# A change to a kernel

A Trainium2 kernel in raw Bass. Each change is traced through the code before it is run; then its result is given, and at the end why.

## The inputs

From the reference program:

~~~python
D_MODEL = 1024
BATCH = 1
SEQ = 256
DEPTH = 1
MIX_WIDTH = D_MODEL
POOL_WIDTH = MIX_WIDTH // 2
POOL_WINDOWS = (2, 4, 8, 16)
N_POOL_GROUPS = len(POOL_WINDOWS)
POOL_GROUP_DIM = POOL_WIDTH // N_POOL_GROUPS
ATTN_WIDTH = MIX_WIDTH - POOL_WIDTH
HEAD_DIM = 64
N_ATTN_HEADS = ATTN_WIDTH // HEAD_DIM
DILATED_BRANCHES = ((128, 1), (512, 4), (2048, 16))
ATTN_BLOCK = 128
IN_WIDTH = POOL_WIDTH + 3 * ATTN_WIDTH
N_REL_BUCKETS = 32
REL_MAX_EXACT = N_REL_BUCKETS // 2
REL_MAX_DISTANCE = 2048
N_EXPERTS = 32
TOP_K = 4
D_EXPERT = D_MODEL
SWIGLU_LIMIT = 7.0
SWIGLU_ALPHA = 1.702
MOE_BLOCK = 128
PLE_DIM = 256
NORM_EPS = 1e-6
NEG_INF = -1e30
DEPTH_2 = 2
N_A_LAYERS = DEPTH_2 // 2
N_B_LAYERS = DEPTH_2 - N_A_LAYERS
LRU_WIDTH = D_MODEL
LRU_HEADS = 8
LRU_BLOCK = LRU_WIDTH // LRU_HEADS
CONV_WIDTH = 4
LRU_C = 8.0
ATTN_HEADS = 16
ATTN_HEAD_DIM = 64
ATTN_WIDTH_2 = ATTN_HEADS * ATTN_HEAD_DIM
Q_BLOCK = 128
PEER_HEADS = 8
PEER_NKEYS = 128
PEER_TOPK = 16
PEER_QDIM = 256
def setup_inputs(seed=0):
    out = dict(first_inputs(seed))
    for name, value in second_inputs(seed + 1).items():
        if name != "x":
            out[name + "_2"] = value
    return out
def setup_inputs(seed=0):
    import zlib
    import numpy as np
    out = dict(_drawn_inputs(seed))
    spreads = {}
    factors = {'b_gate_up': 8.0,
     'b_down': 8.0,
     'g_ple': 6.614,
     'norm_mix_2': 5.139,
     'a_b_r_2': 8.0,
     'a_b_i_2': 8.0,
     'kv_norm_2': 14.609,
     'norm_ffn_2': 35.966,
     'norm_ple_2': 64.0,
     'final_norm_2': 8.045}
    for name, (base, spread) in spreads.items():
        noise = np.random.default_rng([zlib.crc32(name.encode()), seed]).standard_normal(out[name].shape)
        drawn = base * np.exp(spread * noise) if base else spread * noise
        out[name] = __import__('jax').numpy.asarray(drawn.astype(out[name].dtype))
    for name, factor in factors.items():
        out[name] = (out[name] * factor).astype(out[name].dtype)
    return out
~~~

## The kernel

This version passes the check below. Parts that the changes do not touch are left out, as marked.

~~~python
from contextlib import ExitStack
import numpy as np
import concourse.bass as bass
import concourse.mybir as mybir
F32 = mybir.dt.float32
F32R = mybir.dt.float32r
BF16 = mybir.dt.bfloat16
I32 = mybir.dt.int32
U32 = mybir.dt.uint32
ACT = mybir.ActivationFunctionType
ALU = mybir.AluOpType
AX_X = mybir.AxisListType.X
P = 128
T = 256
D = 1024
DT = D // P
TT = T // P
W = DT * T
BANK = 512
EPS = 1e-6
# ... lines 21 to 27 left out
EXPERTS, TOP_K = 32, 4
CAP = 64
# ... lines 30 to 38 left out
PH, PTOP, PKEYS = 8, 16, 128
ROWS, MORE_ROWS, MORE_AT = 8, 1, 168
ROW = 2 * D
UNITS = TT * PH
PICKS = UNITS * PTOP
SHARE = 2
SHARES = PTOP // SHARE
PHASES = 2 * TT
PHASE = PH * PTOP
TICKS = PHASE // SHARE
DIAGS = 8
SIDE = P // 2
LAST_MERGE = 56
BIG = 16 * ROW
ADD, PROJ, SQUARE, SCALE, TURN, GAIN, GATE, SIGMOID, GATED = 0, 0, 0, 1, 1, 2, 2, 6, 7
SQUARE2, SCALE2, TURN2, GAIN2 = 7, 8, 8, 9
KEY, VALUE, KEY_COPY, KEY_TURN, KEY_KEEP, VALUE_KEEP = 9, 13, 13, 14, 15, 17
QUERY, QUERY_COPY, QUERY_TURN, QUERY_KEEP = 17, 21, 21, 22
HEADS, GROUP, GROUPS = 22, 4, HEADS2 // 4
SOFT, LOGS, MASKED, SUMS, ARGUE, EXPS, CAUSAL, WEIGH, KEEP = 1, 2, 3, 3, 5, 5, 6, 6, 7
# ... lines 59 to 65 stand in the diff
MERGED_BEFORE = 8
SECOND_CHOICE = {0: 1, 1: 2, 3: 3}
THIRD_ASK, THIRD_COPY, THIRD_SCORE = (3, 4), 4, 5
ADD_NEXT, SQUARE_NEXT, SUM_NEXT, ROOT_NEXT, NORM_NEXT = 2, 3, 5, 6, 7
FIRST_NEXT, NEXT_CHUNKS, NEXT_COPY, ASK_HERE, ASK_NEXT = 8, 2, 12, 15, 23
# ... lines 71 to 78 left out
EARLY, RESIDENT = 16, 11
AHEAD = (EARLY, RESIDENT)
SCRATCH = 4096
C_IDENT, C_ONES, C_TRIU, C_NTRI, C_NONES, C_IOTA = (P * k for k in range(6))
# ... lines 83 to 105 left out
def plan():
    first, n = {}, 0
# ... lines 108 to 115 left out
        first[name] = n
        n += chunks
    return first
def ring_plan(first):
    begin, end = first["proj_0"], first["late"] + DT - 2
# ... lines 121 to 124 left out
def row_buffer(k):
    return k % ROWS if k < MORE_AT else (k - MORE_AT + ROWS) % (ROWS + MORE_ROWS)
ROW_COUNT = []
for _k in range(PHASES * PHASE):
    ROW_COUNT.append(sum(row_buffer(m) == row_buffer(_k) for m in range(_k + 1)))
def chosen(f, t):
    if f == 0:
        return [FIRST_CHOICES[t]] if t in FIRST_CHOICES else []
    now = [(PH * f + 2 + j // 4, j % 4) for j in range(24) if int(1.75 * j) == t]
    if f < PHASES - 1 and CHOOSE <= t < CHOOSE + 8:
        now.append((PH * (f + 1) + (t - CHOOSE) // 4, (t - CHOOSE) % 4))
# ... lines 136 to 141 stand in the diff
    def __init__(self, eng, sem):
        self.eng, self.sem, self.n, self.turns = eng, sem, 0, 0
    def mark(self, ins):
        ins.then_inc(self.sem, 1)
        self.n += 1
        return self.n
    def wait(self, n=None):
        self.eng.wait_ge(self.sem, self.turns + (self.n if n is None else n))
    def link(self, ins):
        self.mark(ins)
        self.wait()
    def enter(self, turn, per, begin=0):
# ... lines 154 to 157 left out
def program(nc, io, out):
    first = plan()
    slot, slot_loads, freed_by = ring_plan(first)
    with ExitStack() as ctx:
# ... lines 162 to 173 left out
        eps = sb("eps", [P, 2])
# ... lines 175 to 177 left out
        ps = ctx.enter_context(nc.psum_tensor("ps", [P, 8, BANK], F32))
        toeplitz = nc.dram_tensor("toeplitz", (HEADS1, P, SPAN), F32, kind="Internal").ap()
        bias_rows = nc.dram_tensor("bias_rows", (HEADS1, SPAN), F32, kind="Internal").ap()
        ident, ones = con[:, C_IDENT:C_IDENT + P], con[:, C_ONES:C_ONES + P]
        triu, ntri = con[:, C_TRIU:C_TRIU + P], con[:, C_NTRI:C_NTRI + P]
        nones, iota = con[:, C_NONES:C_NONES + P], con[:, C_IOTA:C_IOTA + P]
        def col(name, k=0):
            a, n = PARAMS[name]
            return par[:, a + k:a + k + 1]
        def tile(buf, c, n=T):
# ... lines 188 to 194 left out
        attn_loaded, bias_loaded = sem("attn_loaded"), sem("bias_loaded")
        x_ready, h_ready = sem("x_ready"), sem("h_ready")
        sq_ready, ss_done, rms_ready = sem("sq_ready"), sem("ss_done"), sem("rms_ready")
        eps_ready, p_loaded = sem("eps_ready"), sem("p_loaded")
# ... lines 199 to 212 left out
        S = {n: sem(n) for n in names}
# ... lines 214 to 216 left out
        kept_loaded = sem("kept_loaded")
        a_out_loaded, a_out_used = [sem(f"a_out_loaded{k}") for k in range(2)], sem("a_out_used")
        rows_loaded = [sem(f"rows_loaded{k}") for k in range(ROWS + MORE_ROWS)]
# ... lines 220 to 265 left out
        at = lambda a, n: big[:, CHAIN + a:CHAIN + a + n]
        xk, hd, hd2 = hT, xT[:, 0:D], xT[:, D:2 * D]
        k2, v2, q2 = at(0, 2 * D), at(2 * D, 2 * D), hd
        scr, gatebuf = at(4 * D, D), at(5 * D, D)
# ... lines 270 to 272 left out
        late = [at(k * D, D) for k in range(4)]
        g_arg, g_rest = (small[:, 3456 + SHARE * k:3456 + SHARE * (k + 1)] for k in range(2))
        ss, rt, rr = (small[:, 3400 + 16 * k:3416 + 16 * k] for k in range(3))
        PLE, LRU, FINAL, FFN = 0, 2, 4, 6
# ... lines 277 to 298 left out
        p_sum, p_rec, p_nmax = (small[:, 960 + k * UNITS:960 + (k + 1) * UNITS] for k in range(3))
        r_tok, r_neg = small[:, 1008:1009], small[:, 1009:1010]
        cv = small[:, 1024:1024 + PICKS]
        rows_at = small[:, 1280:1280 + PICKS].bitcast(U32)
        dots, acts, coef = (small[:, 1536 + k * PICKS:1536 + (k + 1) * PICKS] for k in range(3))
        diag_at = small[:, 2304:2304 + DIAGS * SIDE]
        fold = small[:, 2816:2816 + SIDE]
        def rows(n):
            b = row_buffer(n)
            if b < ROWS:
                return big[:, b * ROW:(b + 1) * ROW]
            return ring[:, CHAIN_RING:RING, :].rearrange("p k d -> p (k d)")
        def diagonal(n):
            return diag_at[:, n % DIAGS * SIDE:(n % DIAGS + 1) * SIDE]
        def sides_of_rows():
            return slice(0, SIDE), slice(SIDE, P)
        def merged(f):
            return MERGED_BEFORE + f + 1
        def tok_bank(f):
            return (6, 0, 2, 0)[f]
        def out_bank(f):
            return (2, 4, 6, 4)[f]
        def pair_a(q):
            return (2, 0, 2, 2)[q]
        def pair_b(q):
            return (6, 4, 6, 6)[q]
        def update(q, i):
            return (0, 3, 6, 8)[q] + i
        def turn_no(q, i):
            return (0, 3, 6, 7)[q] + i
        def gains_before(q, i):
            return (0, 16, 32, 36)[q] + (0, 4, 12)[i]
        w_router = small[:, 3520:3520 + DT * EXPERTS]
        w_down_bias, w_first_proj = spare[0:EXPERTS, 0:D], [tile(spare, 1 + c, D) for c in range(2)]
# ... lines 333 to 344 left out
        def _(sync):
# ... lines 346 to 457 left out
                    sync.wait_ge(S["tile_done"], 1)
# ... lines 459 to 475 left out
            sync.wait_ge(w_used, first["proj_1"] + 2)
            sync.dma_start(pT[:, :], io["p2"][1]).then_inc(p_loaded, 16)
            sync.wait_ge(w_used, first["keys1_1"] + 1)
            for k in range(2 + DT):
                w = (io["ple_w_proj"] if k < 2 else io["ple_w_gate"])[1]
                c = k if k < 2 else k - 2
                if k < len(late):
                    sync.dma_start(late[k], w[c * P:(c + 1) * P, :]).then_inc(kept_loaded, 16)
                else:
                    load(first["late"] + k - len(late), w[c * P:(c + 1) * P, :])
# ... lines 486 to 492 stand in the diff
        @block.tensor
        def _(pe):
            def chunk(n):
                pe.wait_ge(w_loaded[slot[n]], 16 * slot_loads[n])
                return ring[:, slot[n], :]
# ... lines 498 to 590 left out
            def finish_bank(b):
                for c in range(5, DT):
                    pe.wait_ge(S["mix_ready"], 4 + (c - 4) + 1)
                    w = chunk(first["w_out"] + c)
                    for e in (2 * b, 2 * b + 1):
                        last = pe.matmul(half(0, e), w[:, e * P:(e + 1) * P], msrc(c), start=False, stop=(c == DT - 1),
                                         skip_group_check=True)
# ... lines 598 to 802 left out
                        last.then_inc(S["tile_done"], 1)
# ... lines 804 to 818 left out
                pe.wait_ge(S["sq_tile"], 2 * j + 2)
# ... lines 820 to 845 left out
            def out_tile(tt, cs):
                for c in cs:
                    pe.wait_ge(S["gated_ready"], tt * DT + c + 1)
                    pe.wait_ge(a_out_loaded[c // 6], (96, 32)[c // 6])
                    for e in range(DT):
                        last = pe.matmul(ps[:, OUT_TILE_BANK[tt] + e // 4, (e % 4) * P:(e % 4 + 1) * P], a_out[c][:, e * P:(e + 1) * P],
                                         tile(mT, c)[:, tt * P:(tt + 1) * P], start=(c == 0 and e % 4 == 0),
                                         stop=(c == DT - 1), skip_group_check=True)
                    if tt:
                        last.then_inc(a_out_used, 1)
                    elif c == DT - 1:
                        last.then_inc(S["tile_done"], 1)
            def second_branch(cs):
                if cs[0] == 0:
# ... lines 860 to 876 stand in the diff
                        w = ple_chunk(2 + c) if seg == "ple_" else chunk(first[f"{seg}{q}"] + c)
                        for z in range(2):
                            last = pe.matmul(ps[:, bank + z, :], src[:, blocks(c)], w[:, z * BANK:(z + 1) * BANK],
                                             start=(c == 0), stop=(c == DT - 1), skip_group_check=True)
                        last.then_inc(ple_used if seg == "ple_" else w_used, 1)
                def key_value(z, src, bank, cs):
                    for c in cs:
                        k = z * DT + c
                        if k < AHEAD[q]:
                            pe.wait_ge(kept_loaded, 16 * EARLY)
# ... lines 887 to 893 left out
                        last.then_inc(w_used if k >= AHEAD[q] else S["kept_used"], 1)
                def turned(src, bank):
                    for c in range(DT):
                        last = pe.transpose(ps[:, bank + c // 4, blocks(c % 4)], src[:, blocks(c)], ident)
                    return last
                def turn(i, bank):
                    pe.wait_ge(S["hs_ready"], turn_no(q, i) + 1)
                    turned(scr, bank).then_inc(S["h_turned"], 1)
                def gained(i, act_ops, dve_ops):
                    pe.wait_ge(S["hd_act"], gains_before(q, i) + act_ops)
                    pe.wait_ge(S["hd_dve"], gains_before(q, i) + dve_ops)
                def two(at_tick):
                    return range(2 * (t - at_tick), 2 * (t - at_tick) + 2) if at_tick <= t < at_tick + 4 else ()
                def project(tile_):
                    for c in range(2):
                        w = ple_chunk(c)
                        for z in range(2):
                            last = pe.matmul(ps[:, B + z, :], tile(pT, c)[:, blocks(tile_)], w[:, z * BANK:(z + 1) * BANK],
# ... lines 912 to 930 stand in the diff
                    pe.wait_ge(S["xk_ready"], update(q, 0) + 1)
                    pe.wait_ge(p_loaded, 16 * (5 + q // 2))
                    project(tt)
                if q == LAST - 1 and t == LAST_PROJ:
                    pe.wait_ge(S["xk_ready"], update(q, 1) + 1)
                    project(1)
                if t == TURN:
                    turn(0, A)
                if two(GATE):
                    if t == GATE:
# ... lines 941 to 963 left out
                for g in range(GROUPS):
# ... lines 965 to 978 left out
                    if t == HEADS + GROUP * g + SUMS:
# ... lines 980 to 982 left out
                        for b in range(2):
                            z = ps[:, bank + b, 0:2 * n * P].rearrange("p (i j t) -> p i j t", i=2, j=n)
                            two_heads = slice(2 * b, 2 * b + 2)
                            last = pe.matmul(z[:, :, tt, :], ntri, spm[:, two_heads, :], start=False, stop=True,
                                             skip_group_check=True)
                            if tt:
                                pe.matmul(z[:, :, 0, :], ntri, sp_all[:, two_heads, 0, :], start=False, stop=True,
                                          skip_group_check=True)
                                last = pe.matmul(z[:, :, 0, :], nones, spm[:, two_heads, :], start=False, stop=True,
                                                 skip_group_check=True)
# ... lines 993 to 1045 left out
            def residual(tt):
                pe.wait_ge(S["idx_ready"], PH)
                if tt:
                    pe.wait_ge(S["x_kept"], 2)
                for c in range(DT):
                    last = pe.transpose(ps[:, 4 + c // 4, (c % 4) * P:(c % 4 + 1) * P],
                                        tile(xT, c)[:, tt * P:(tt + 1) * P], ident)
                last.then_inc(S["h_turned"], 1)
# ... lines 1054 to 1059 stand in the diff
                            bank = out_bank(f) + (z if by_halves else r)
                            last = pe.matmul(ps[tokens_ if by_halves else at, bank, :], diagonal(k)[tokens_, :],
# ... lines 1062 to 1067 stand in the diff
                pe.matmul(ps[low, out_bank(f) + 1, :], ident[high, high], gatebuf[high, 0:BANK], start=True, stop=True,
                          skip_group_check=True)
                pe.matmul(ps[high, out_bank(f), :], ident[low, low], gatebuf[low, 0:BANK], start=True, stop=True,
                          skip_group_check=True).then_inc(S["tile_done"], 1)
            def first_queries(g, cs):
# ... lines 1073 to 1082 left out
                if cs[-1] == DT - 1:
                    last.then_inc(S["tile_done"], 1)
# ... lines 1085 to 1144 left out
            pe.wait_ge(S["x_kept"], 4)
            for f in range(1, PHASES):
                if f >= 2:
                    pe.wait_ge(S["scores_kept"], 4 + 4 * (f - 1))
                for t in range(TICKS):
                    if f == LAST and t == LAST_MERGE:
                        merge(f)
# ... lines 1152 to 1159 stand in the diff
            act.wait_ge(eps_ready, 2)
            for j in range(4):
                act.wait_ge(x_loaded[j], 16)
                act.activation(tile(mT, j, 512), tile(xT, j, 512), ACT.Square).then_inc(sq_ready, 1)
            act.wait_ge(ss_done, 1)
            act.activation(rs[:, 0:T], ps[:, 7, 0:T], ACT.Sqrt, scale=1.0 / D, bias=eps[:, 0:1]).then_inc(rms_ready, 1)
# ... lines 1166 to 1200 left out
            for tt in range(TT):
                act.wait_ge(S["htok_done"], tt + 1)
                for b in range(2):
                    act.activation(mT[:, tt * D + b * BANK:tt * D + (b + 1) * BANK], ps[:, 2 * tt + b, :], ACT.Copy,
                                   scale=r_col[:, tt:tt + 1]).then_inc(S["htok_ready"], 1)
            for tt in range(TT):
                act.wait_ge(S["neg_top"], tt + 1)
                act.activation(r_exp[:, tt * 4:tt * 4 + 4], r_max[:, tt * 8:tt * 8 + 4], ACT.Exp,
                               bias=r_nmax[:, tt:tt + 1], accum_out=r_sum[:, tt:tt + 1]).then_inc(S["gate_exp"], 1)
# ... lines 1210 to 1273 left out
                    act.activation(of_tile(buf, b, tt), of_tile(xT, b, tt), ACT.Square).then_inc(S["sq_tile"], 1)
            def tile_root(j):
                tt = j % TT
                bias = eps[:, 1:2] if LRU <= j < FINAL else eps[:, 0:1]
# ... lines 1278 to 1284 left out
                    act.wait_ge(S["tile_done"], 1)
# ... lines 1286 to 1305 left out
                    act.wait_ge(S["tile_done"], 3)
# ... lines 1307 to 1309 left out
            for tt in range(TT):
                here = slice(tt * P, (tt + 1) * P)
                for k, name in enumerate(("b_r", "b_i")):
                    act.wait_ge(S["gates_done"], 2 * tt + k + 1)
                    for h in range(DT):
                        act.activation(tile(lru[2 + k], h)[:, here], narrow(2 * k, h), ACT.Sigmoid,
                                       bias=col(name, h)).then_inc(S["ri_ready"], 1)
# ... lines 1317 to 1322 left out
                for b in range(2):
                    act.wait_ge(S["lru_e"], 2 * tt + b + 1)
                    act.activation(of_tile(lru[2], b, tt), of_tile(lru[5], b, tt), ACT.Sqrt).then_inc(S["lru_sqrt"], 1)
# ... lines 1326 to 1328 left out
            def chain(q, t):
                tt, A, B = q % TT, pair_a(q), pair_b(q)
# ... lines 1331 to 1334 left out
                halves = lambda buf, z: buf[:, z * BANK:(z + 1) * BANK]
                def square(i):
                    m = update(q, i)
                    act.wait_ge(S["xk_ready"], m + 1)
                    step.link(act.activation(scr, x, ACT.Square, accum_out=ss[:, m:m + 1]))
                    act.activation(rt[:, m:m + 1], ss[:, m:m + 1], ACT.Sqrt, scale=1.0 / D, bias=eps[:, 0:1])\
                        .then_inc(S["rms_kept"], 1)
                def gain(i, bank, *gains):
                    act.wait_ge(S["h_turned"], TT + turn_no(q, i) + 1)
                    for dst, name, at in gains:
# ... lines 1345 to 1368 stand in the diff
                        act.wait_ge(S["kept_used"], EARLY + RESIDENT + DT)
                    for z in range(2):
                        act.activation(halves(gatebuf, z), ps[:, A + z, :], ACT.Sigmoid).then_inc(S["gate_kept"], 1)
                if t == SQUARE2:
                    square(1)
                if q >= TT:
                    return
                if t == GAIN2:
                    gain(1, A, (hd, "kv_norm", 0), (hd2, "norm_mix", DT))
                if t == KEY_COPY:
                    act.wait_ge(S["kept_used"], EARLY * q + DT)
                    for z in range(2):
                        act.copy(halves(scr, z), ps[:, B + z, :]).then_inc(S["k_copied"], 1)
                if t == KEY_KEEP:
                    act.wait_ge(S["k_turned"], q + 1)
                    for z in range(2):
                        act.copy(halves(k2[:, tt * D:(tt + 1) * D], z), ps[:, B + z, :]).then_inc(S["k2_ready"], 1)
# ... lines 1386 to 1394 left out
                for g in reversed(range(GROUPS)):
# ... lines 1396 to 1403 left out
                    if t == HEADS + GROUP * g + LOGS:
                        a = a_buf[:, 0:cols]
                        step.wait()
                        act.activation(a, a, ACT.Ln, bias=1.0).then_inc(S["ln_ready"], 1)
# ... lines 1408 to 1410 left out
                    if t == HEADS + GROUP * g + KEEP:
                        act.wait_ge(S["o_done"], no + 1)
                        act.copy(gatebuf[:, 2 * g * P:2 * (g + 1) * P], ps[:, bank, 0:2 * P]).then_inc(S["o_ready"], 1)
                if t == SQUARE3:
                    square(2)
                if t == GAIN3:
                    gain(2, B, (hd, "norm_ffn", DT))
                for z in range(2):
                    if t == ASK_COPY[z]:
                        used_through(act, f"ask{z}_{q}", 8)
                        for b in range(2):
                            act.copy(halves(pq2[:, z * D:(z + 1) * D], b), ps[:, A + b, :]).then_inc(S["pq_ready"], 1)
                    if t == SCORE_KEEP[z]:
                        used_through(act, f"keys{z}_{q}", 1)
# ... lines 1425 to 1430 stand in the diff
                act.copy(gatebuf[low, 0:BANK], ps[low, out_bank(f) + 1, :]).then_inc(S["sums_kept"], 1)
            def queries(z, tt):
                if tt:
                    used_through(act, ("wqa", "wqb")[z], DT)
                else:
                    act.wait_ge(S["tile_done"], 8)
                if z:
                    act.wait_ge(S["scored"], 4 + tt)
                for b in range(2):
                    act.copy(tile(asked(z, tt), b, BANK), ps[:, ask_bank(z, tt) + b, :]).then_inc(S["pq_ready"], 1)
            def first_queries(gs):
                for g in gs:
                    es = QUERY_GROUPS[g]
                    act.wait_ge(S["tile_done"], 5 + g)
# ... lines 1445 to 1447 left out
            def keep(z):
                act.wait_ge(S["scored"], 4 + 2 * z)
                for b in range(2):
                    act.copy(tile(mT, 2 * z + b, BANK), ps[:, score_bank(z, 1) + b, :]).then_inc(S["scores_kept"], 1)
            def exps(n):
                act.wait_ge(S["cv_ready"], n + 1)
                u = n % UNITS
                e = cv[:, u * PTOP:(u + 1) * PTOP]
# ... lines 1456 to 1476 stand in the diff
            branch(1)
            first_queries([1])
            exps(0)
            for f in range(PHASES):
                for t in range(TICKS):
# ... lines 1482 to 1503 left out
                    if f == 0 and t in (6 * SHARES + 1, 7 * SHARES + 1):
                        tt = t // SHARES - 6
                        act.wait_ge(S["h_turned"], tt + 1)
                        for z in range(2):
                            act.copy(xk[:, tt * D + z * BANK:tt * D + (z + 1) * BANK], ps[:, 4 + z, :])\
                                .then_inc(S["x_kept"], 1)
                    if f == LAST and t == LAST_MERGE:
# ... lines 1511 to 1518 stand in the diff
            link, mark = step.link, step.mark
            def norm(k, gains, dsts=(hT,), sem_=h_ready):
                dve.wait_ge(rms_ready, k + 1)
                link(dve.reciprocal(rs[:, T:2 * T], rs[:, 0:T]))
                for dst, (name, at) in zip(dsts, gains):
                    for c in range(DT):
                        dve.scalar_tensor_tensor(tile(dst, c), tile(xT, c), col(name, at + c), rs[:, T:2 * T],
# ... lines 1526 to 1530 left out
            dve.memset(eps[:, 1:2], EPS * EPS).then_inc(eps_ready, 1)
            dve.memset(eps[:, 0:1], EPS).then_inc(eps_ready, 1)
            dve.wait_ge(par_loaded, 16)
            for c in range(DT):
                dve.wait_ge(x_loaded[c // 2], 16)
                dve.tensor_scalar(tile(hT, c), tile(xT, c), col("g_mix", c), None, ALU.mult).then_inc(S["u_ready"], 1)
            def sum_squares(j, to, src, at):
                dve.wait_ge(sq_ready, at + j + 1)
                ins = dve.tensor_tensor(to, to if j > 1 else tile(src, 0, 512), tile(src, j, 512), ALU.add)
# ... lines 1540 to 1771 left out
                dve.wait_ge(S["sq_tile"], 2 * j + 2)
# ... lines 1773 to 1787 left out
                dve.wait_ge(S["sq_tile"], 2 * (j if j < FINAL else j - 2) + 2)
# ... lines 1789 to 1848 left out
                    dve.wait_ge(S["tile_done"], 2)
# ... lines 1850 to 1899 left out
            def scanned(tt, b):
# ... lines 1901 to 1905 left out
                if tt:
                    begin, part = u[:, :, 0:1], corner_part[:, 0:4].unsqueeze(2)
# ... lines 1908 to 1930 left out
                    dve.wait_ge(S["tile_done"], 4)
# ... lines 1932 to 1973 left out
            def rows_of(n):
# ... lines 1975 to 1977 left out
                for which in range(2):
# ... lines 1979 to 1986 left out
                    link(dve.tensor_reduce(i12[:, which * PTOP:(which + 1) * PTOP], pk, AX_X, ALU.add))
# ... lines 1988 to 1990 left out
            def choose(n, piece):
                if piece < 2:
                    best_keys(n, piece)
                elif piece == 2:
                    best_pairs(n)
# ... lines 1996 to 2040 stand in the diff
                n = tt + 1
                x = xk[:, tt * D:(tt + 1) * D]
                halves = lambda buf, z: buf[:, z * BANK:(z + 1) * BANK]
                pair = lambda bank, cols: ps[:, bank:bank + 2, 0:cols // 2]
                sides = lambda buf, cols: buf[:, 0:cols].rearrange("p (b d) -> p b d", b=2)
                def add(bank):
                    for z in range(2):
                        ins = dve.tensor_tensor(halves(x, z), ps[:, bank + z, :], halves(x, z), ALU.add)
                    ins.then_inc(S["xk_ready"], 1)
                def rms(i):
                    m = update(q, i)
                    dve.wait_ge(S["rms_kept"], m + 1)
                    link(dve.reciprocal(rr[:, m:m + 1], rt[:, m:m + 1]))
                    return rr[:, m:m + 1]
                def scale(i):
                    dve.tensor_scalar(scr, x, rms(i), None, ALU.mult).then_inc(S["hs_ready"], 1)
                def gain(i, bank, *gains):
                    dve.wait_ge(S["h_turned"], TT + turn_no(q, i) + 1)
                    for dst, name, at in gains:
                        for c in range(4, DT):
                            dve.tensor_scalar(dst[:, c * P:(c + 1) * P], ps[:, bank + 1, (c - 4) * P:(c - 3) * P],
# ... lines 2062 to 2080 stand in the diff
                        link(dve.tensor_tensor(halves(gatebuf, z), ps[:, B + z, :], halves(gatebuf, z), ALU.mult))
                        ins = dve.tensor_tensor(halves(x, z), halves(gatebuf, z), halves(x, z), ALU.add)
                    ins.then_inc(S["xk_ready"], 1)
                if q >= TT:
                    if t == SCALE2:
                        r = rms(1)
                        dve.wait_ge(bias_loaded, 64)
                        for z in range(2):
                            dve.scalar_tensor_tensor(halves(scr, z), halves(x, z), r, halves(hd2, z),
                                                     op0=ALU.mult, op1=ALU.mult).then_inc(S["out_ready"], 1)
# ... lines 2091 to 2095 left out
                if t == VALUE_KEEP:
                    if q:
                        used_through(dve, f"kv{q}", 16 - RESIDENT)
                    else:
                        dve.wait_ge(S["kept_used"], EARLY)
# ... lines 2101 to 2127 left out
            def keep_sums(f):
                high = sides_of_rows()[1]
                dve.wait_ge(S["rows_used"], PHASE * f + (2 * LAST_MERGE if f == LAST else PHASE))
                dve.tensor_copy(gatebuf[high, 0:BANK], ps[high, out_bank(f), :]).then_inc(S["sums_kept"], 1)
# ... lines 2132 to 2138 left out
            for f in range(PHASES):
                for t in range(TICKS):
                    share(f, t)
                    if f == 0 and t in SECOND_CHOICE:
                        choose(1, SECOND_CHOICE[t])
                    if f == 0 and t == ADD_NEXT:
                        add_recurrent(1)
                    if f == 0 and t == SUM_NEXT:
                        sum_blocks(FFN + 1)
                    if f == 0 and t == NORM_NEXT:
                        tile_norm(FFN + 1, lambda c: col("norm_ffn", c))
                    if f == LAST and t == LAST_MERGE:
# ... lines 2151 to 2158 stand in the diff
            pool.dma_start(bias_rows, row).then_inc(S["toep_loaded"], 16)
            pool.wait_ge(S["toep_loaded"], 16)
            pool.dma_start(toeplitz, bias_rows.unsqueeze(1).broadcast_to((HEADS1, P, SPAN))).then_inc(S["toep_loaded"], 16)
            pool.wait_ge(S["toep_loaded"], 32)
            for h in range(HEADS1):
# ... lines 2164 to 2168 left out
            for n in range(2 * UNITS):
                pool.wait_ge(S["idx_ready"], n + 1)
                for k in range(n * PTOP, (n + 1) * PTOP):
                    if k >= MORE_AT + MORE_ROWS:
                        pool.wait_ge(S["rows_used"], k + 1 - ROWS - MORE_ROWS)
                    elif k >= MORE_AT:
                        pool.wait_ge(w_used, first["proj_0"])
                    elif k >= ROWS:
                        pool.wait_ge(S["rows_used"], k + 1 - ROWS)
# ... lines 2178 to 2185 left out
def kernel(**inputs):
# ... lines 2187 to 2192 left out
    def by_partition(w, blocks):
        e, rows, width = w.shape
# ... lines 2195 to 2243 left out
~~~

## The check

Each version is built for the chip and then run in the instruction-level simulator with its race detector on. The run must end, and the outputs must be finite and agree with the reference within bounds. A version can fail by a data race, a semaphore race, a deadlock, NaN or inf, wrong values, a read of memory that it has not written, or a refusal by the build. The simulator fills memory that was never written with NaN and refuses most reads of bytes that still belong to an earlier tile.

## Change 1, to the kernel above

~~~diff
--- before.py
+++ after.py
@@ -59,7 +59,6 @@
 MERGE, ADD3, SQUARE3, SCALE3, TURN3, GAIN3 = 39, 43, 43, 44, 44, 45
 ASK, ASK_COPY, SCORE, SCORE_KEEP = (45, 49), (49, 53), (49, 53), (50, 54)
 TOKENS, CHOOSE = 54, 51
-TAIL_TICKS = 9
 TANH_UNITS = 3, 4
 GELU_CUBE, GELU_SLOPE = 0.044715, (2.0 / np.pi) ** 0.5
 LAST, LAST_PROJ = PHASES - 1, 40
@@ -136,6 +135,8 @@
     return now
 def group_of(hp):
     return [hp in es for es in QUERY_GROUPS].index(True)
+def parts(f, t):
+    return range(SHARE) if (f, t) == (LAST, TICKS - 1) else range(0, SHARE, SHARE)
 def by_tanh(f, t):
     return 1 <= f <= TT and t // SHARES in TANH_UNITS
 class Tally:
@@ -486,7 +487,7 @@
             sync.dma_start(hd2, io["final_row"].partition_broadcast(P)).then_inc(bias_loaded, 16)
             for tt in range(TT):
                 for z in range(2):
-                    sync.wait_ge(S["out_ready"], 2 * tt + z + 1)
+                    sync.wait_ge(S["out_ready"], 2 * tt + (2 if tt else z + 1))
                     sync.dma_start(out[tt * P:(tt + 1) * P, z * BANK:(z + 1) * BANK], scr[:, z * BANK:(z + 1) * BANK])\
                         .then_inc(S["out_stored"], 16)
             sync.wait_ge(S["out_stored"], 64)
@@ -860,17 +861,17 @@
                     pe.wait_ge(S["yg_ready"], 2)
                 one_tile("a_y", hsrc, 1, 4, cs=cs)
             out_tile(0, range(DT))
+            def late_chunk(k):
+                if k >= len(late):
+                    return chunk(first["late"] + k - len(late))
+                pe.wait_ge(kept_loaded, 16 * (EARLY + len(late)))
+                return late[k]
             def chain(q, t):
                 tt, A, B = q % TT, pair_a(q), pair_b(q)
                 n = tt + 1
                 blocks = lambda c: slice(c * P, (c + 1) * P)
                 def ple_chunk(k):
-                    if q < TT:
-                        return chunk(first[f"proj_{q}"] + k)
-                    if k >= len(late):
-                        return chunk(first["late"] + k - len(late))
-                    pe.wait_ge(kept_loaded, 16 * (EARLY + len(late)))
-                    return late[k]
+                    return chunk(first[f"proj_{q}"] + k) if q < TT else late_chunk(k)
                 ple_used = w_used if q < TT else S["kept_used"]
                 def stationary(seg, src, bank, cs):
                     for c in cs:
@@ -912,19 +913,6 @@
                                              start=(c == 0), stop=(c == 1), skip_group_check=True)
                         if q < TT:
                             last.then_inc(w_used, 1)
-                if q == LAST:
-                    if t == TURN:
-                        pe.wait_ge(S["xk_ready"], update(q, 0) + 1)
-                        turned(xk[:, tt * D:(tt + 1) * D], A).then_inc(S["h_turned"], 1)
-                    if t == GATE:
-                        gained(0, 4, 4)
-                    if GATE <= t < GATE + 2:
-                        z = t - GATE
-                        for c in range(DT):
-                            last = pe.matmul(ps[:, A + z, :], hd[:, blocks(c)], ple_chunk(2 + c)[:, z * BANK:(z + 1) * BANK],
-                                             start=(c == 0), stop=(c == DT - 1), skip_group_check=True)
-                        last.then_inc(S["kept_used"], 1)
-                    return
                 if t == ADD:
                     merge(q)
                 if t == PROJ:
@@ -1054,6 +1042,9 @@
             def picks(f, t):
                 for k in range(f * PHASE + t * SHARE, f * PHASE + (t + 1) * SHARE):
                     pe.wait_ge(S["diags_ready"], k + 1)
+                    if k == PHASES * PHASE - 1:
+                        last_row(k)
+                        return
                     by_halves = f == LAST and t >= LAST_MERGE
                     for r, tokens_ in enumerate(sides_of_rows()):
                         for z, at in enumerate(sides_of_rows()):
@@ -1062,6 +1053,30 @@
                                              rows(k)[tokens_, D + z * BANK:D + (z + 1) * BANK],
                                              start=(k % PHASE == 0), stop=((k + 1) % PHASE == 0), skip_group_check=True)
                     last.then_inc(S["rows_used"], 1)
+            def last_row(k):
+                for z in range(2):
+                    for tokens_ in sides_of_rows():
+                        last = pe.matmul(ps[tokens_, out_bank(LAST) + z, :], diagonal(k)[tokens_, :],
+                                         rows(k)[tokens_, D + z * BANK:D + (z + 1) * BANK],
+                                         start=False, stop=True, skip_group_check=True)
+                    last.then_inc(S["tile_done"], 1)
+            def ending():
+                blocks = lambda c: slice(c * P, (c + 1) * P)
+                x, gate = xk[:, D:2 * D], pair_a(LAST)
+                for z in range(2):
+                    pe.wait_ge(S["xk_ready"], update(LAST, z) + 1)
+                    for c in range(4 * z, 4 * z + 4):
+                        last = pe.transpose(ps[:, tok_bank(LAST) + z, blocks(c % 4)], x[:, blocks(c)], ident)
+                    last.then_inc(S["h_turned"], 1)
+                for part in range(2):
+                    for z in range(2):
+                        for c in range(4 * part, 4 * part + 4):
+                            if z == 0:
+                                pe.wait_ge(S[("hd_act", "hd_dve")[c % 4 // 2]], gains_before(LAST, 0) + 2 * part + c % 2 + 1)
+                            last = pe.matmul(ps[:, gate + z, :], hd[:, blocks(c)], late_chunk(2 + c)[:, z * BANK:(z + 1) * BANK],
+                                             start=(c == 0), stop=(c == DT - 1), skip_group_check=True)
+                        if part:
+                            last.then_inc(S["kept_used"], 1)
             def merge(f):
                 low, high = sides_of_rows()
                 pe.wait_ge(S["sums_kept"], 2 * f + 2)
@@ -1152,8 +1167,7 @@
                         pe.wait_ge(S["tile_done"], merged(f))
                     picks(f, t)
                     chain(f - 1, t)
-            for t in range(TAIL_TICKS):
-                chain(3, t)
+            ending()
         @block.scalar
         def _(act):
             step = Tally(act, act_step)
@@ -1345,24 +1359,13 @@
                         for c in range(4):
                             act.activation(dst[:, c * P:(c + 1) * P], ps[:, bank, c * P:(c + 1) * P], ACT.Copy,
                                            scale=col(name, at + c)).then_inc(S["hd_act"], 1)
-                if t == ADD and q < LAST:
+                if t == ADD:
                     keep_sums(q)
-                if t == SQUARE and q < LAST:
+                if t == SQUARE:
                     square(0)
                 if t == GAIN:
                     gain(0, A, (hd, "norm_ple", q // TT * DT))
-                    if q == LAST:
-                        act.wait_ge(S["out_stored"], 32)
-                        square(0)
-                if t == SIGMOID and q == LAST:
-                    m = update(q, 0)
-                    act.wait_ge(S["hs_ready"], turn_no(q, 0) + 1)
-                    for z in range(2):
-                        act.wait_ge(S["kept_used"], EARLY + RESIDENT + DT + z + 1)
-                        act.activation(halves(gatebuf, z), ps[:, A + z, :], ACT.Sigmoid, scale=rr[:, m:m + 1])\
-                            .then_inc(S["gate_kept"], 1)
-                    act.activation(rt[:, 15:16], eps[:, 0:1], ACT.Sqrt)
-                elif t == SIGMOID:
+                if t == SIGMOID:
                     if q < TT:
                         used_through(act, f"ple_{q}", 8)
                     else:
@@ -1425,6 +1428,35 @@
                         act.wait_ge(S["idx_ready"], PH * (q + 2))
                         for b in range(2):
                             act.copy(tile(mT, 2 * z + b, BANK), ps[:, B + b, :]).then_inc(S["scores_kept"], 1)
+            def ending():
+                x, m = xk[:, D:2 * D], update(LAST, 0)
+                halves = lambda buf, z: buf[:, z * BANK:(z + 1) * BANK]
+                for z in range(2):
+                    act.wait_ge(S["h_turned"], TT + turn_no(LAST, 0) + z + 1)
+                    for c in range(2):
+                        act.activation(halves(hd, z)[:, c * P:(c + 1) * P], ps[:, tok_bank(LAST) + z, c * P:(c + 1) * P], ACT.Copy,
+                                       scale=col("norm_ple", DT + 4 * z + c)).then_inc(S["hd_act"], 1)
+                act.wait_ge(S["xk_ready"], update(LAST, 1) + 1)
+                act.wait_ge(S["out_stored"], 32)
+                step.link(act.activation(scr, x, ACT.Square, accum_out=ss[:, m:m + 1]))
+                act.activation(rt[:, m:m + 1], ss[:, m:m + 1], ACT.Sqrt, scale=1.0 / D, bias=eps[:, 0:1])\
+                    .then_inc(S["rms_kept"], 1)
+                act.wait_ge(S["hs_ready"], turn_no(LAST, 0) + 1)
+                for z in range(2):
+                    act.wait_ge(S["kept_used"], EARLY + RESIDENT + DT + z + 1)
+                    act.activation(halves(gatebuf, z), ps[:, pair_a(LAST) + z, :], ACT.Sigmoid, scale=rr[:, m:m + 1])\
+                        .then_inc(S["gate_kept"], 1)
+                    if z:
+                        act.activation(rt[:, 15:16], eps[:, 0:1], ACT.Sqrt)
+                    act.wait_ge(S["xk_ready"], update(LAST, 2 + z) + 1)
+                    act.activation(halves(scr, z), halves(x, z), ACT.Square, accum_out=ss[:, m + 1 + z:m + 2 + z])\
+                        .then_inc(S["sq_tile"], 1)
+                act.wait_ge(S["sq_tile"], 14)
+                act.wait_ge(eps_ready, 3)
+                act.activation(rt[:, m + 1:m + 2], ss[:, m + 2:m + 3], ACT.Sqrt, scale=1.0 / D, bias=rt[:, m + 2:m + 3])\
+                    .then_inc(S["rms_kept"], 1)
+                act.wait_ge(S["hs_ready"], turn_no(LAST, 0) + 4)
+                act.activation(halves(scr, 0), halves(gatebuf, 0), ACT.Copy, scale=rr[:, m + 1:m + 2]).then_inc(S["out_ready"], 1)
             def keep_sums(f):
                 low = sides_of_rows()[0]
                 act.wait_ge(S["rows_used"], PHASE * f + (2 * LAST_MERGE if f == LAST else PHASE))
@@ -1456,21 +1488,23 @@
                 act.activation(e, e, ACT.Exp, scale=r_tok if n < PH else 1.0, bias=p_nmax[:, u:u + 1],
                                accum_out=p_sum[:, u:u + 1]).then_inc(S["cv_exp"], 1)
             def share(f, t):
-                n = f * TICKS + t
-                k = n * SHARE
-                act.wait_ge(S["dots_ready"], n + 1)
-                at = slice(k % PICKS, k % PICKS + SHARE)
-                if by_tanh(f, t):
-                    act.activation(acts[:, at], g_arg, ACT.Tanh, scale=GELU_SLOPE).then_inc(S["gelu_ready"], 1)
-                else:
-                    act.activation(acts[:, at], dots[:, at], ACT.Gelu_apprx_tanh, scale=1.0 if f else r_tok)\
-                        .then_inc(S["gelu_ready"], 1)
-                act.wait_ge(S["coef_ready"], n + 1)
-                for k in range(n * SHARE, (n + 1) * SHARE):
-                    if k >= DIAGS:
-                        act.wait_ge(S["rows_used"], k + 1 - DIAGS)
-                    act.activation(diagonal(k), fold, ACT.Copy, scale=coef[:, k % PICKS:k % PICKS + 1])\
-                        .then_inc(S["diags_ready"], 1)
+                for i, begin in enumerate(parts(f, t)):
+                    n = f * TICKS + t + i
+                    k = (f * TICKS + t) * SHARE + begin
+                    size = SHARE // len(parts(f, t))
+                    act.wait_ge(S["dots_ready"], n + 1)
+                    at = slice(k % PICKS, k % PICKS + size)
+                    if by_tanh(f, t):
+                        act.activation(acts[:, at], g_arg, ACT.Tanh, scale=GELU_SLOPE).then_inc(S["gelu_ready"], 1)
+                    else:
+                        act.activation(acts[:, at], dots[:, at], ACT.Gelu_apprx_tanh, scale=1.0 if f else r_tok)\
+                            .then_inc(S["gelu_ready"], 1)
+                    act.wait_ge(S["coef_ready"], n + 1)
+                    for k in range(k, k + size):
+                        if k >= DIAGS:
+                            act.wait_ge(S["rows_used"], k + 1 - DIAGS)
+                        act.activation(diagonal(k), fold, ACT.Copy, scale=coef[:, k % PICKS:k % PICKS + 1])\
+                            .then_inc(S["diags_ready"], 1)
             tile_squares(mT, 0, 16)
             first_queries([0])
             tile_root(FFN)
@@ -1511,8 +1545,7 @@
                         keep_sums(f)
                     if f:
                         chain(f - 1, t)
-            for t in range(TAIL_TICKS):
-                chain(3, t)
+            ending()
         @block.vector
         def _(dve):
             step = Tally(dve, dve_step)
@@ -1996,45 +2029,79 @@
                 else:
                     rows_of(n)
             def share(f, t):
-                n = f * TICKS + t
                 u = f * PH + t // SHARES
+                u16 = u % UNITS
                 if t == 0:
                     dve.wait_ge(S["tok_ready"], f + 1)
                 tok = ps[:, tok_bank(f):tok_bank(f) + 2, :].rearrange("p b d -> p (b d)")
-                for k in range(n * SHARE, (n + 1) * SHARE):
-                    dve.wait_ge(rows_loaded[row_buffer(k)], 16 * ROW_COUNT[k])
-                    r = rows(k)[:, 0:D]
-                    ins = dve.scalar_tensor_tensor(r, r, 1.0, tok, op0=ALU.mult, op1=ALU.mult,
-                                                   accum_out=dots[:, k % PICKS:k % PICKS + 1])
+                for i, begin in enumerate(parts(f, t)):
+                    n = f * TICKS + t + i
+                    first_row = (f * TICKS + t) * SHARE + begin
+                    size = SHARE // len(parts(f, t))
+                    at = slice(first_row % PICKS, first_row % PICKS + size)
+                    for k in range(first_row, first_row + size):
+                        dve.wait_ge(rows_loaded[row_buffer(k)], 16 * ROW_COUNT[k])
+                        r = rows(k)[:, 0:D]
+                        ins = dve.scalar_tensor_tensor(r, r, 1.0, tok, op0=ALU.mult, op1=ALU.mult,
+                                                       accum_out=dots[:, k % PICKS:k % PICKS + 1])
+                        if by_tanh(f, t):
+                            mark(ins)
                     if by_tanh(f, t):
-                        mark(ins)
-                u16 = u % UNITS
-                at = slice(n * SHARE % PICKS, n * SHARE % PICKS + SHARE)
-                if by_tanh(f, t):
-                    step.wait()
-                    link(dve.scalar_tensor_tensor(g_arg, dots[:, at], GELU_CUBE, dots[:, at], op0=ALU.mult, op1=ALU.mult))
-                    dve.scalar_tensor_tensor(g_arg, g_arg, 1.0, dots[:, at], op0=ALU.add, op1=ALU.mult)\
-                        .then_inc(S["dots_ready"], 1)
-                else:
-                    ins.then_inc(S["dots_ready"], 1)
-                if t % SHARES == 0:
-                    dve.wait_ge(S["cv_exp"], u + 1)
-                    link(dve.reciprocal(p_rec[:, u16:u16 + 1], p_sum[:, u16:u16 + 1]))
+                        step.wait()
+                        link(dve.scalar_tensor_tensor(g_arg, dots[:, at], GELU_CUBE, dots[:, at], op0=ALU.mult, op1=ALU.mult))
+                        dve.scalar_tensor_tensor(g_arg, g_arg, 1.0, dots[:, at], op0=ALU.add, op1=ALU.mult)\
+                            .then_inc(S["dots_ready"], 1)
+                    else:
+                        ins.then_inc(S["dots_ready"], 1)
+                    if t % SHARES == 0:
+                        dve.wait_ge(S["cv_exp"], u + 1)
+                        link(dve.reciprocal(p_rec[:, u16:u16 + 1], p_sum[:, u16:u16 + 1]))
+                        if by_tanh(f, t):
+                            link(dve.tensor_scalar(p_rec[:, u16:u16 + 1], p_rec[:, u16:u16 + 1], 0.5, None, ALU.mult))
                     if by_tanh(f, t):
-                        link(dve.tensor_scalar(p_rec[:, u16:u16 + 1], p_rec[:, u16:u16 + 1], 0.5, None, ALU.mult))
-                if by_tanh(f, t):
-                    mark(dve.scalar_tensor_tensor(g_rest, dots[:, at], p_rec[:, u16:u16 + 1], cv[:, at],
-                                                  op0=ALU.mult, op1=ALU.mult))
-                for which, piece in chosen(f, t):
-                    choose(which, piece)
-                dve.wait_ge(S["gelu_ready"], n + 1)
-                if by_tanh(f, t):
-                    step.wait()
-                    dve.scalar_tensor_tensor(coef[:, at], acts[:, at], 1.0, g_rest, op0=ALU.add, op1=ALU.mult)\
-                        .then_inc(S["coef_ready"], 1)
-                else:
-                    dve.scalar_tensor_tensor(coef[:, at], acts[:, at], p_rec[:, u16:u16 + 1], cv[:, at],
-                                             op0=ALU.mult, op1=ALU.mult).then_inc(S["coef_ready"], 1)
+                        mark(dve.scalar_tensor_tensor(g_rest, dots[:, at], p_rec[:, u16:u16 + 1], cv[:, at],
+                                                      op0=ALU.mult, op1=ALU.mult))
+                    for which, piece in chosen(f, t):
+                        choose(which, piece)
+                    dve.wait_ge(S["gelu_ready"], n + 1)
+                    if by_tanh(f, t):
+                        step.wait()
+                        dve.scalar_tensor_tensor(coef[:, at], acts[:, at], 1.0, g_rest, op0=ALU.add, op1=ALU.mult)\
+                            .then_inc(S["coef_ready"], 1)
+                    else:
+                        dve.scalar_tensor_tensor(coef[:, at], acts[:, at], p_rec[:, u16:u16 + 1], cv[:, at],
+                                                 op0=ALU.mult, op1=ALU.mult).then_inc(S["coef_ready"], 1)
+            def ending():
+                x, m = xk[:, D:2 * D], update(LAST, 0)
+                halves = lambda buf, z: buf[:, z * BANK:(z + 1) * BANK]
+                dve.wait_ge(S["x_kept"], 4)
+                for z in range(2):
+                    dve.wait_ge(S["tile_done"], merged(LAST) + z + 1)
+                    dve.tensor_tensor(halves(x, z), ps[:, out_bank(LAST) + z, :], halves(x, z), ALU.add)\
+                        .then_inc(S["xk_ready"], 1)
+                for z in range(2):
+                    dve.wait_ge(S["h_turned"], TT + turn_no(LAST, 0) + z + 1)
+                    for c in range(2, 4):
+                        dve.tensor_scalar(halves(hd, z)[:, c * P:(c + 1) * P], ps[:, tok_bank(LAST) + z, c * P:(c + 1) * P],
+                                          col("norm_ple", DT + 4 * z + c), None, ALU.mult).then_inc(S["hd_dve"], 1)
+                dve.wait_ge(S["rms_kept"], m + 1)
+                dve.reciprocal(rr[:, m:m + 1], rt[:, m:m + 1]).then_inc(S["hs_ready"], 1)
+                dve.wait_ge(bias_loaded, 64)
+                for z in range(2):
+                    dve.wait_ge(S["gate_kept"], 2 * LAST + z + 1)
+                    link(dve.tensor_tensor(halves(gatebuf, z), ps[:, pair_b(LAST) + z, :], halves(gatebuf, z), ALU.mult))
+                    dve.tensor_tensor(halves(x, z), halves(gatebuf, z), halves(x, z), ALU.add).then_inc(S["xk_ready"], 1)
+                    dve.wait_ge(S["xk_ready"], update(LAST, 2 + z) + 1)
+                    dve.tensor_tensor(halves(gatebuf, z), halves(x, z), halves(hd2, z), ALU.mult).then_inc(S["hs_ready"], 1)
+                    if z == 0:
+                        dve.wait_ge(S["sq_tile"], 13)
+                        dve.tensor_scalar(rt[:, m + 2:m + 3], ss[:, m + 1:m + 2], 1.0 / D, EPS, ALU.mult, ALU.add)\
+                            .then_inc(eps_ready, 1)
+                dve.wait_ge(S["rms_kept"], m + 2)
+                r = rr[:, m + 1:m + 2]
+                dve.reciprocal(r, rt[:, m + 1:m + 2]).then_inc(S["hs_ready"], 1)
+                dve.wait_ge(S["hs_ready"], turn_no(LAST, 0) + 4)
+                dve.tensor_scalar(halves(scr, 1), halves(gatebuf, 1), r, None, ALU.mult).then_inc(S["out_ready"], 1)
             mask2 = triu.unsqueeze(1).broadcast_to((P, 4, P))
             def chain(q, t):
                 tt, A, B = q % TT, pair_a(q), pair_b(q)
@@ -2062,19 +2129,14 @@
                                               col(name, at + c), None, ALU.mult).then_inc(S["hd_dve"], 1)
                 if t == ADD:
                     dve.wait_ge(S["x_kept"], 2 * tt + 2)
-                    if q < LAST:
-                        keep_sums(q)
+                    keep_sums(q)
                     dve.wait_ge(S["tile_done"], merged(q))
                     dve.wait_ge(S["rows_used"], PHASE * (q + 1))
                     add(out_bank(q))
-                if t == SCALE and q < LAST:
+                if t == SCALE:
                     scale(0)
                 if t == GAIN:
                     gain(0, A, (hd, "norm_ple", q // TT * DT))
-                    if q == LAST:
-                        m = update(q, 0)
-                        dve.wait_ge(S["rms_kept"], m + 1)
-                        dve.reciprocal(rr[:, m:m + 1], rt[:, m:m + 1]).then_inc(S["hs_ready"], 1)
                 if t == GATED:
                     for z in range(2):
                         dve.wait_ge(S["gate_kept"], 2 * q + z + 1)
@@ -2151,8 +2213,7 @@
                         keep_sums(f)
                     if f:
                         chain(f - 1, t)
-            for t in range(TAIL_TICKS):
-                chain(3, t)
+            ending()
         @block.gpsimd
         def _(pool):
             pool.wait_ge(S["row_ready"], 1)
~~~

### Trace

1. Hunks in order.
- `TAIL_TICKS` is removed; `parts` gives `range(2)` at (3, 63) and `[0]` elsewhere.
- sync: the tt=1 stores wait `out_ready` ≥ 4.
- PE: `late_chunk` is hoisted, and the `q == LAST` block of `chain` is removed.
- PE: `last_row` writes banks 4, 5 and increments `tile_done`; `ending` writes banks 0, 1 (transposes) and 2, 3 (gate).
- ACT: the `LAST` branches are removed; new `ending` touches `hd`, `scr`, `gatebuf`, `ss`, `rt`; `share` is split.
- DVE: `share` is split; new `ending` touches `x`, `hd`, `gatebuf`, `rr`, `rt`, `scr`, `eps_ready`; the `LAST` branches are removed.
- All three engines: the tail loop becomes `ending()`.

2. Numbers. LAST=3, PHASE=128, TICKS=64, last row k=511. `out_bank(3)`=4, `tok_bank(3)`=0, `pair_a(3)`=2, `pair_b(3)`=6, `update(3,0)`=8=m, `turn_no(3,0)`=7, `gains_before(3,0)`=36, `merged(3)`=12.

3. Split `share`. At (0,0): n=0, rows 0, 1, size 2, as before. At (3,62): n=254, rows 508, 509. At (3,63): i=0 gives n=255, row 510; i=1 gives n=256, row 511. Both engines count `dots_ready`, `gelu_ready` and `coef_ready` to 256 and then 257. `by_tanh(3,·)` is false, 63 % 8 = 7 skips the reciprocal, and `chosen(3,63)` is empty because int(1.75·23)=40. `diagonal(511)` waits `rows_used` ≥ 504, which row 503 supplies. The counts agree.

4. Row 511 no longer increments `rows_used`, which ends at 511. Does anyone wait for 512? The old `PHASE * (q + 1)` wait at q=3 went with the tail loop. `keep_sums(3)` waits 384+112=496. The pool waits at most 512−9=503. No printed wait is stranded.

5. `tile_done`. `merge(3)` brings it to 12; `last_row` gives 13 and 14; DVE waits 12+z+1 = 13, 14. After 13, DVE reads bank 4 while PE writes bank 5, a different bank. The halves in `last_row` come from two row tiles into one bank, but on partitions 0–63 and 64–127. The Trainium skill, "PSUM — Partial Sum Buffer", ties the measured collision to one bank × quadrant, and these quadrants are disjoint. The addressing `ps[tokens_, out_bank + z]` equals that of the `by_halves` rows 496–510, with `start=False`. The increment sits on the last-issued matmul; the same page has matmuls complete in program order.

6. `xk_ready`. It stands at 8 after `chain(2)` GATED. The adds give 9 and 10. PE waits `update(3,z)+1` = 9, 10, since the offsets (0,4,12) belong to `gains_before` and `update` is 8+i. The gated adds give 11 and 12, waited as `update(3,2+z)+1` on ACT and DVE. Every value has a single producer on DVE.

7. Transposes into banks 0, 1, which hold `tok`. DVE's last read is the dot for row 511. It increments `dots_ready` 257 on completion, then ACT's gelu, coef 257 and `diags_ready` 512 follow, which PE waits before `last_row`. The overwrite is ordered.

8. ACT and DVE on one bank. PE raises `h_turned` to 10 after bank 0 is written and to 11 after bank 1. ACT's `ending`:
`act.wait_ge(S["h_turned"], TT + turn_no(LAST, 0) + z + 1)`, then for c=0,1 it reads `ps[:, tok_bank(LAST) + z, c * P:(c + 1) * P]`.
DVE's `ending` has the same wait, `TT + turn_no(LAST, 0) + z + 1`, then for c=2,3 it reads `ps[:, tok_bank(LAST) + z, c * P:(c + 1) * P]`.
At z=0 both wait for 10; ACT reads bank 0, columns 0–255, and DVE reads bank 0, columns 256–511, both on all 128 partitions. At z=1 both wait for 11 and do the same on bank 1.

9. Does anything order these two readers? ACT increments `hd_act` and DVE `hd_dve`; in the printed lines only PE waits on them. Between its adds and these reads DVE waits only on `h_turned`. ACT's next wait after these reads is `xk_ready` 10, which DVE raised before its reads. No edge runs either way, and the same increment releases both. The old `gain` kept them apart: ACT read `ps[:, bank, ...]` and DVE `ps[:, bank + 1, ...]`. The Trainium skill, "PSUM — Partial Sum Buffer", states that two different engines on one bank × quadrant raise the collision error, a ScalarE read with a VectorE read included and at disjoint columns too, and that colliding readers get wrong data. This is a PSUM bank conflict on bank 0, repeated on bank 1.

10. Gate matmuls. ACT's `hd_act` 37..40 cover chunks 0, 1, 4, 5; DVE's `hd_dve` 37..40 cover 2, 3, 6, 7. PE's wait is 36+2·part+c%2+1: c=0→act 37, c=3→dve 38, c=4→act 39, c=7→dve 40. These match. Banks 2, 3 were last read by the Sigmoid of `chain(2)`, which gates DVE's GATED step and so `xk_ready` 8. Each bank gets `start` once, at c=0. `kept_used` rises to 36 and 37, from 16+11+8=35, as ACT waits. Removing `w_used` increments is not in play: the removed block had none.

11. First norm. The Square into `scr` waits `xk_ready` 10 and `out_stored` 32. `rms_kept` 9 feeds the reciprocal, and `hs_ready` 8 feeds the Sigmoid's `rr[:, 8]`. `gatebuf` was read by `merge(3)`, earlier on PE than the increment to `kept_used` 36. The Square's read of `x` precedes `rms_kept` 9, which DVE passes before rewriting `x`.

12. Second norm. The half Squares write `scr` after `step.link` and fill `ss[9]`, `ss[10]`. `sq_tile` 13, 14 assume a prior count of 12; the calls of `tile_squares` are partly left out. DVE writes `rt[10]` = ss[9]/D + EPS and raises `eps_ready` to 3; ACT then forms sqrt(ss[10]/D + rt[10]), the full mean square plus EPS. `hs_ready` runs 9, 10 for the products and 11 for the reciprocal, waited as 7+4 by both engines. DVE's write of `scr` half 1 follows `rms_kept` 10, which follows `sq_tile` 14. The arithmetic is right.

13. Stores. `out_ready` 3 and 4 now come from two engines in either order; both tt=1 stores wait 4, which only both increments together reach.

14. Weighing. The counts close and the values are formed correctly, apart from one prior count that is left out. The one fault is in steps 8 and 9: ACT and DVE read banks 0 and 1 with nothing between them on any schedule. Both accesses are reads, which leaves some chance that the detector lets them through. The forecast is a data race, reported as a PSUM bank conflict at the first gains of `ending`.

Verdict before the run: it fails with a data race (chance of passing: 22 in 100).

### Result

The version failed with a data race.

~~~text
PsumBankConflict: PSUM bank conflict (core 0): Activation READ(ps) and the earlier DVE READ(ps) both use PSUM bank 0, partitions 0-31, and nothing orders them: the earlier instruction is DVE instruction #3014 and engine Activation is only synchronized with DVE instructions through #3011.
Prior Instruction I-17111 : DVE TensorScalarPtr out=[dt.float32@xT_set+384:[[2048, 128], [1, 128]]] in=[dt.float32@ps_set+384:[[4096, 128], [1, 128]], dt.float32@par_set+151:[[164, 128], [1, 1]]] op0=AluOpType.mult reverse0=False op1=AluOpType.bypass reverse1=False apply_transpose=False is_tensor_scalar_addr=False is_scalar_tensor_tensor=False is_tensor_tensor_scan=False negate_second_output=False  update:S[hd_dve]++1
Current Instruction I-11427 : ACT Activation wait:S[h_turned]>=10 out=[dt.float32@xT_set:[[2048, 128], [1, 128]]] in=[dt.float32@ps_set:[[4096, 128], [1, 128]], 0, dt.float32@par_set+148:[[164, 128], [1, 1]], 0] func=ActivationFunctionType.Copy  update:S[hd_act]++1
~~~

## Trying a fix

Steps 8 and 9 found it: at z=0 ACT's current read of `ps`, released by `h_turned` ≥ 10, and DVE's earlier read at `ps`+384 (c=3) share bank 0. Giving bank 0 wholly to ACT and bank 1 to DVE cures both passes.

~~~diff
--- before.py
+++ after.py
@@ -1073,5 +1073,5 @@
                         for c in range(4 * part, 4 * part + 4):
                             if z == 0:
-                                pe.wait_ge(S[("hd_act", "hd_dve")[c % 4 // 2]], gains_before(LAST, 0) + 2 * part + c % 2 + 1)
+                                pe.wait_ge(S[("hd_act", "hd_dve")[part]], gains_before(LAST, 0) + c % 4 + 1)
                             last = pe.matmul(ps[:, gate + z, :], hd[:, blocks(c)], late_chunk(2 + c)[:, z * BANK:(z + 1) * BANK],
                                              start=(c == 0), stop=(c == DT - 1), skip_group_check=True)
@@ -1432,9 +1432,8 @@
                 x, m = xk[:, D:2 * D], update(LAST, 0)
                 halves = lambda buf, z: buf[:, z * BANK:(z + 1) * BANK]
-                for z in range(2):
-                    act.wait_ge(S["h_turned"], TT + turn_no(LAST, 0) + z + 1)
-                    for c in range(2):
-                        act.activation(halves(hd, z)[:, c * P:(c + 1) * P], ps[:, tok_bank(LAST) + z, c * P:(c + 1) * P], ACT.Copy,
-                                       scale=col("norm_ple", DT + 4 * z + c)).then_inc(S["hd_act"], 1)
+                act.wait_ge(S["h_turned"], TT + turn_no(LAST, 0) + 1)
+                for c in range(4):
+                    act.activation(halves(hd, 0)[:, c * P:(c + 1) * P], ps[:, tok_bank(LAST), c * P:(c + 1) * P], ACT.Copy,
+                                   scale=col("norm_ple", DT + c)).then_inc(S["hd_act"], 1)
                 act.wait_ge(S["xk_ready"], update(LAST, 1) + 1)
                 act.wait_ge(S["out_stored"], 32)
@@ -2080,9 +2079,8 @@
                     dve.tensor_tensor(halves(x, z), ps[:, out_bank(LAST) + z, :], halves(x, z), ALU.add)\
                         .then_inc(S["xk_ready"], 1)
-                for z in range(2):
-                    dve.wait_ge(S["h_turned"], TT + turn_no(LAST, 0) + z + 1)
-                    for c in range(2, 4):
-                        dve.tensor_scalar(halves(hd, z)[:, c * P:(c + 1) * P], ps[:, tok_bank(LAST) + z, c * P:(c + 1) * P],
-                                          col("norm_ple", DT + 4 * z + c), None, ALU.mult).then_inc(S["hd_dve"], 1)
+                dve.wait_ge(S["h_turned"], TT + turn_no(LAST, 0) + 2)
+                for c in range(4):
+                    dve.tensor_scalar(halves(hd, 1)[:, c * P:(c + 1) * P], ps[:, tok_bank(LAST) + 1, c * P:(c + 1) * P],
+                                      col("norm_ple", DT + 4 + c), None, ALU.mult).then_inc(S["hd_dve"], 1)
                 dve.wait_ge(S["rms_kept"], m + 1)
                 dve.reciprocal(rr[:, m:m + 1], rt[:, m:m + 1]).then_inc(S["hs_ready"], 1)
~~~

Each bank now has one reader: ACT takes chunks 0 to 3 after `h_turned` 10, DVE chunks 4 to 7 after 11. Both still add four increments, and PE waits 37 to 40 on `hd_act` for part 0 and on `hd_dve` for part 1. No space changes. The remaining risk is a fault that the early stop hid, such as the prior `sq_tile` count or a later order in `ending`; the recount found none. Chance of passing: 85 in 100.

The patched version passed the check.

The run confirms that, with ACT alone reading bank 0 and DVE alone bank 1, the values still agree with the reference; the patched version was not run on a chip. The patch cures the fault. It gives up sharing each half: ACT now gains all of chunks 0 to 3, and DVE starts only at `h_turned` 11. The three hunks belong together and were tested together.

## Why change 1 failed

The rule is in the Trainium skill, "PSUM — Partial Sum Buffer": two engines may not touch one bank × quadrant at once, reads and disjoint columns included. What protected these lines before was the old `gain`: its two engines shared one wait, but ACT read `bank` and DVE `bank + 1`. By that page, where the two reads overlap in time, a chip raises the collision error and the colliding readers mostly get wrong data (not run).

The trace in hindsight. Steps 8 and 9 decided it, and they hold. The message settles the doubt in step 14: the detector reports a read against a read. The failing run stopped before it could report the repeat on bank 1, and the patched version does not have it. Step 12's prior `sq_tile` count of 12 and step 10's last reader of banks 2, 3 rested partly on left-out lines; the patched version keeps those waits and banks and passes, which clears them in the simulator only.

To carry over. When a change splits the evacuation of a PSUM result between ScalarE and VectorE, list the bank and quadrant each engine reads after each wait. A split by columns inside one bank, on the same quadrants and released by the same increment, is a conflict even when both only read, unless something else orders the two engines.
